# A change to a kernel

A Trainium2 kernel in raw Bass. Each change is traced through the code before it is run; then its result is given, and at the end why.

## The inputs

From the reference program:

~~~python
D_MODEL = 1024
BATCH = 1
SEQ = 256
DEPTH = 2
CTX_LEN = 256
GRID_W = 64
EPS = 1e-6
N_MOD = 6
HEAD_DIM = 64
ATTN_WIDTH = D_MODEL // 2
N_HEADS = ATTN_WIDTH // HEAD_DIM
N_KV_HEADS = 2
Q_PER_KV = N_HEADS // N_KV_HEADS
ROPE_THETA = 10000.0
ATTN_BLOCK = 128
SSD_WIDTH = D_MODEL - ATTN_WIDTH
SSD_HEAD_DIM = 64
SSD_HEADS = SSD_WIDTH // SSD_HEAD_DIM
SSD_GROUPS = 2
HEADS_PER_GROUP = SSD_HEADS // SSD_GROUPS
D_STATE = 128
CONV_WIDTH = 5
SSD_CHUNK = 128
D_FF = -(-8 * D_MODEL // (3 * 256)) * 256
Q_DIM = N_HEADS * HEAD_DIM
KV_DIM = N_KV_HEADS * HEAD_DIM
BC_DIM = SSD_GROUPS * D_STATE
XBC_DIM = SSD_WIDTH + 2 * BC_DIM
IN_DIM = Q_DIM + 2 * KV_DIM + SSD_WIDTH + XBC_DIM + SSD_HEADS
IN_SPLITS = (Q_DIM, Q_DIM + KV_DIM, Q_DIM + 2 * KV_DIM, Q_DIM + 2 * KV_DIM + SSD_WIDTH,
             Q_DIM + 2 * KV_DIM + SSD_WIDTH + XBC_DIM)
N_HEADS_2 = D_MODEL // HEAD_DIM
N_KV_HEADS_2 = 4
GROUP = N_HEADS_2 // N_KV_HEADS_2
RMS_EPS = 1e-6
NEG_INF = -1e30
def setup_inputs(seed=0):
    out = dict(first_inputs(seed))
    for name, value in second_inputs(seed + 1).items():
        if name != "x":
            out[name + "_2"] = value
    return out
def setup_inputs(seed=0):
    import zlib
    import numpy as np
    out = dict(_drawn_inputs(seed))
    spreads = {}
    factors = {'q_norm': 8.0,
     'k_norm': 8.0,
     'conv_b': 3.399,
     'd_skip': 2.742,
     'attn_gain_2': 3.714,
     'b_ada_2': 3.697,
     'kv_gain_2': 8.0,
     'b_kv_ada_2': 8.0,
     'cmp_pe_k_2': 5.642}
    for name, (base, spread) in spreads.items():
        noise = np.random.default_rng([zlib.crc32(name.encode()), seed]).standard_normal(out[name].shape)
        drawn = base * np.exp(spread * noise) if base else spread * noise
        out[name] = jnp.asarray(drawn.astype(out[name].dtype))
    for name, factor in factors.items():
        out[name] = (out[name] * factor).astype(out[name].dtype)
    return out
~~~

## The kernel

This version passes the check below. Parts that the changes do not touch are left out, as marked.

~~~python
import math
import numpy as np
import concourse.bass as bass
from concourse import mybir
# ... lines 5 to 10 stand in the diff
P = 128
D = 1024
KD = D // P
T = 256
NT = T // P
EPS = 1e-6
NEG = -1e30
TAKEN = -3e38
HD = 64
LAT, CTX = 0, 1
# ... lines 21 to 25 left out
FCOL = 256
NEXP = 8
# ... lines 28 to 31 left out
class Engine:
    def __init__(self, nc, engine, name):
        self.e, self.sem, self.n, self.met = engine, nc.alloc_semaphore(name), 0, {}
    def now(self):
        return (self.sem, self.n)
    def wait(self, *marks):
        for sem, value in marks:
            if value > self.met.get(sem.name, 0):
                self.e.wait_ge(sem, value)
                self.met[sem.name] = value
    def op(self, f, *a, after=(), **k):
        self.wait(*after, self.now())
        return self.free(f, *a, **k)
    def free(self, f, *a, **k):
        f(*a, **k).then_inc(self.sem, 1)
        self.n += 1
        return self.now()
class Slot:
    def __init__(self, nc, name, ap):
        self.ap, self.sem, self.n, self.reader = ap, nc.alloc_semaphore(name), 0, None
def bc(ap, axis, n):
    shape = list(ap.shape)
    return ap.unsqueeze(axis).broadcast_to(shape[:axis] + [n] + shape[axis:])
def constants():
    p = np.arange(P)
    tri = (p[:, None] <= p[None, :]).astype(np.float32)
    c = {"ident": np.eye(P, dtype=np.float32), "ones": np.ones((P, P), np.float32)}
    c["tri"] = np.stack([tri, tri.T], 1)
    c["trineg"] = np.where(c["tri"] > 0, 0.0, NEG).astype(np.float32)
    pos = np.arange(T)
    fr = (np.float32(ROPE_THETA) ** (-np.arange(16, dtype=np.float32) / np.float32(16))).astype(np.float32)
    ang = np.concatenate([(pos // 64).astype(np.float32)[:, None] * fr, (pos % 64).astype(np.float32)[:, None] * fr], 1)
    cos, sin = np.cos(ang.astype(np.float64)), np.sin(ang.astype(np.float64))
    tab = np.stack([np.concatenate([cos, cos], 1), np.concatenate([-sin, sin], 1)], 1)
    c["axial"] = tab.reshape(NT, P, 2, HD).transpose(1, 0, 2, 3).astype(np.float32)
    inv = np.float32(1.0) / (np.float32(ROPE_THETA) ** (np.arange(0, HD, 2, dtype=np.float32) / np.float32(HD)))
    c["inv"] = np.broadcast_to(inv.astype(np.float32), (P, 32)).copy()
    key = np.arange(T)
    tok = (np.arange(NT)[None, :] * P + p[:, None])
    c["causal"] = np.where(key[None, None, :] <= tok[:, :, None], 0.0, NEG).astype(np.float32)
    end = np.arange(NCMP) * CMPS + CMPL - 1
    ok = end[None, None, :] <= tok[:, :, None]
    c["cmpmask"] = np.stack([np.where(ok, 0.0, NEG), ok], 2).astype(np.float32)
    c["iota"] = np.broadcast_to(np.arange(P, dtype=np.float32), (P, P)).copy()
    sel = np.zeros((2, 2, P), np.float32)
    sel[0, 0], sel[1, 1] = 1.0, 1.0
    c["sel"] = sel
    return c
def build(nc, i, out):
    sp = Engine(nc, nc.sync, "s_sp")
    pe = Engine(nc, nc.tensor, "s_pe")
    ve = Engine(nc, nc.vector, "s_ve")
    ac = Engine(nc, nc.scalar, "s_ac")
    po = Engine(nc, nc.gpsimd, "s_po")
# ... lines 86 to 104 stand in the diff
    const = {}
    s_par = nc.alloc_semaphore("s_par")
    par = [0]
    def param(dst, src):
        nc.scalar.dma_start(dst, src).then_inc(s_par, 16)
        par[0] += 16
    for name, arr in constants().items():
        flat = arr.reshape(arr.shape[0], -1)
        buf = sb("c_" + name, list(flat.shape))
        param(buf[:], nc.inline_tensor(flat, name="k_" + name).ap())
        const[name] = buf
# ... lines 116 to 122 left out
    ccol = sb("ccol", [P, 3, KD])
    cs = sb("cs", [P, KD, 4])
    gcol = sb("gcol", [P, 9, KD])
    for n, name in enumerate(["c", "c_ctx", "c_2"]):
        src = i[name] if name == "c_ctx" else i[name][0]
        param(ccol[:, n, :], src.rearrange("(p k) -> p k", k=KD))
    gains = [("norm_mix_pre", 0), ("norm_mix_pre", 1), ("norm_ffn_pre", 0), ("norm_ffn_pre", 1),
             ("attn_gain_2", 0), ("attn_gain_2", 1), ("ffn_gain_2", 0), ("ffn_gain_2", 1), ("kv_gain_2", None)]
    for n, (name, l) in enumerate(gains):
        src = i[name] if l is None else i[name][l]
        param(gcol[:, n, :], src.rearrange("(p k) -> p k", k=KD))
    qkn = sb("qkn", [P, 2, 2, HD])
    dtp = sb("dtp", [P, 2, 3, 2, 8])
    ssdn = sb("ssdn", [P, 512])
    for l in range(2):
# ... lines 138 to 143 left out
        taps = (xn, tmp)[l]
        param(taps[0:5, :], i["conv_w"][l])
        param(taps[5:6, :], i["conv_b"][l:l + 1])
    posi = sb("posi", [P, NT], I32)
    with nc.allow_non_contiguous_dma(reason="256 positions"):
        param(posi[:], i["positions_2"][0].rearrange("(t p) -> p t", p=P))
    wr = sb("wr", [P, KD, NEXP])
    param(wr[:], i["moe_w_router_2"][0].rearrange("(p k) e -> p k e", k=KD))
    w2 = sb("w2", [P, 2, 2, HD])
    pe16 = sb("pe16", [16, 2, P])
# ... lines 154 to 156 left out
    for s, name in ((LAT, "x"), (CTX, "ctx")):
        param(x[:, s], i[name][0].rearrange("(t p) d -> p t d", p=P))
    convp = sb("convp", [P, 2, KD, 6])
    col = sb("col", [P, 2, 3, 2, KD])
    st = sb("st", [P, 64])
    rope2 = sb("rope2", [P, NT, 2, HD])
# ... lines 163 to 169 left out
    def bank_for_pe(b):
        pe.wait(*bank_free[b])
        return psum[:, b, :]
    def read_by(b, *marks):
        bank_free[b] = list(marks)
    def load_rows(*pairs):
        ac.wait(ve.now(), ac.now())
        for dst, src in pairs:
            nc.scalar.dma_start(dst, src).then_inc(s_row, 16)
# ... lines 179 to 185 left out
    for l in range(2):
        bk = bank_for_pe(l)
        for k in range(KD):
            pe.free(t.transpose, bk[:, 6 * k:6 * k + 6], (xn, tmp)[l][0:6, k * P:(k + 1) * P], ident[0:6, 0:6])
        ve.op(v.tensor_copy, convp[:, l], bk[:, 0:48].rearrange("p (k j) -> p k j", j=6), after=[pe.now()])
        read_by(l, ve.now())
    pe2 = sb("pe2", [P, 2, 16])
# ... lines 193 to 197 left out
    tw = work[:, 0:512].rearrange("p (n t f) -> p n t f", n=8, t=NT)
    ang, kk, r, rc, m = (tw[:, n] for n in range(5))
    c1, c2 = 6.28125, float(np.float32(0.0019350052))
# ... lines 201 to 225 left out
    def fetch(slot, *pairs):
        if slot.reader:
            sp.wait(slot.reader)
        for dst, src in pairs:
            nc.sync.dma_start(dst, src).then_inc(slot.sem, 16)
            slot.n += 16
        return (slot.sem, slot.n)
# ... lines 233 to 243 left out
    def fetch_half(n):
# ... lines 245 to 250 left out
        nc.sync.dma_start(slot.ap[:].rearrange("p (k n) -> p k n", k=4),
                          wv[:, 4 * (n % 2):4 * (n % 2) + 4, j * 512:(j + 1) * 512]).then_inc(slot.sem, 16)
# ... lines 253 to 273 left out
    def modulations():
        load_bias(0)
        for q, ((name, w, b, nt, first, m), j) in enumerate(mod_tiles):
            u = q % NSTAGE
            rows_ = stage[0:m, u * 512:(u + 1) * 512]
            for half in range(2):
                n = 2 * q + half
                look_ahead(n + 1 if allow_ahead[0] else n)
                if half == 0:
# ... lines 283 to 286 left out
                for k in range(4):
                    if k == 0:
                        pe.wait((slot.sem, slot.n))
                        if half == 0:
                            pe.wait(*bank_free[7])
                    mm = t.matmul(psum[0:m, 7, :], cs[:, 4 * half + k, first:first + m], slot.ap[:, k * 512:(k + 1) * 512],
                                  start=(half == 0 and k == 0), stop=(half == 1 and k == 3))
                    if k == 3:
                        mm.then_inc(pe.sem, 1)
                        pe.n += 1
                        slot.reader = pe.now()
                        if half == 1:
                            summed = ve.op(v.tensor_tensor, rows_, rows_, psum[0:m, 7, :], ALU.add,
# ... lines 300 to 306 left out
    def fill(n):
        for _ in range(n):
# ... lines 309 to 320 left out
    def load_columns(job, m, *parts):
# ... lines 322 to 324 left out
        for which, blk, gain in parts:
            for s in range(m):
                for c, row in ((1, blk), (0, blk + 1)):
                    nc.gpsimd.dma_start(col[:, s, which, c, :], row_of[job][s, row * D:(row + 1) * D].rearrange(
                        "(p k) -> p k", k=KD)).then_inc(s_col, 16)
                    cols_n[0] += 16
        for which, blk, gain in parts:
            for s in range(m):
                c0 = col[:, s, which, 0, :]
                ve.op(v.scalar_tensor_tensor, c0, c0, 1.0, gcol[:, gain, :], ALU.add, ALU.mult, after=[(s_col, cols_n[0])])
# ... lines 335 to 338 left out
    def next_gate(u):
        if grow_of and len([1 for x_ in asked if x_[1] == u]) == 0:
# ... lines 341 to 344 left out
            nc.gpsimd.dma_start(grow[:, u, :], row_of[job][s, blk * D:(blk + 1) * D].partition_broadcast(P)).then_inc(s_grow[u], 16)
# ... lines 346 to 348 left out
    def take_gate():
        _, u = asked[0]
        return grow[:, u, :], (s_grow[u], grow_n[u])
    def gate_read():
        _, u = asked.pop(0)
        grow_free[u] = ve.now()
        next_gate(u)
    def rstd(dst, n, width):
        m_ = st[:, 48:48 + width]
        ve.op(v.tensor_scalar, m_, dst, 1.0 / n, EPS, ALU.mult, ALU.add, after=[ac.now()])
        ac.op(a.activation, dst, m_, ACT.Sqrt, after=[ve.now()])
        ve.op(v.reciprocal, dst, dst, after=[ac.now()])
        ve.op(v.tensor_tensor, m_, m_, dst, ALU.mult)
        ve.op(v.tensor_tensor, m_, m_, dst, ALU.mult)
        ve.op(v.tensor_scalar, m_, m_, -0.5, 1.5, ALU.mult, ALU.add)
        ve.op(v.tensor_tensor, dst, dst, m_, ALU.mult)
# ... lines 365 to 373 stand in the diff
                pe.wait(ac.now())
                for k in range(4):
                    pe.free(t.transpose, bk[:, k * P:(k + 1) * P], xn[:, 4 * half + k:D:KD], ident[:])
                for k in range(4):
                    kk_ = 4 * half + k
                    ve.op(v.tensor_scalar, XT[:, kk_, tt * P:(tt + 1) * P], bk[:, k * P:(k + 1) * P],
                          col[:, s, which, 0, kk_:kk_ + 1], col[:, s, which, 1, kk_:kk_ + 1],
                          ALU.mult, ALU.add, after=[pe.now()])
                read_by(half, ve.now())
    def cat_T():
        for tt in range(NT):
            for half in range(2):
                b = 4 + half
                bk = bank_for_pe(b)
                pe.wait(ve.now(), ac.now())
                for k in range(4):
                    pe.free(t.transpose, bk[:, k * P:(k + 1) * P], cat[:, tt, 4 * half + k:D:KD], ident[:])
                ve.op(v.tensor_copy, XT[:, 4 * half:4 * half + 4, tt * P:(tt + 1) * P],
                      bk.rearrange("p (k q) -> p k q", k=4), after=[pe.now()])
                read_by(b, ve.now())
    def product(w, c0, c1, sink, banks):
        wv = w.rearrange("(p k) n -> p k n", k=KD)
        nb = 0
        for c in range(c0, c1, 512):
            n = min(512, c1 - c)
            slot = w_slot()
            tile = slot.ap[:, 0:KD * n].rearrange("p (k n) -> p k n", k=KD)
            pe.wait(fetch(slot, (tile, wv[:, :, c:c + n])))
            pe.wait(ve.now())
            for tt in range(NT):
# ... lines 404 to 406 left out
                for k in range(KD):
                    mm = t.matmul(bk[:, 0:n], XT[:, k, tt * P:(tt + 1) * P], tile[:, k, :],
                                  start=(k == 0), stop=(k == KD - 1))
                mm.then_inc(pe.sem, 1)
# ... lines 411 to 413 left out
    def keep_in(buf):
        def sink(tt, c, n, b):
            if tt == 0:
                ac.op(a.activation, buf[:, tt, c:c + n], psum[:, b, 0:n], ACT.Copy, after=[pe.now()])
                read_by(b, ac.now())
            else:
                ve.op(v.tensor_copy, buf[:, tt, c:c + n], psum[:, b, 0:n], after=[pe.now()])
                read_by(b, ve.now())
        return sink
    def add_normed(s, n):
        g, there = take_gate()
        ve.op(v.tensor_tensor, g, g, prow[:, n, :], ALU.mult, after=[(s_row, rows[0]), there])
# ... lines 426 to 452 stand in the diff
    hb = work[:, 512:1024].rearrange("p (t n) -> p t n", t=NT)
    hT = work[:, 1024:2048].rearrange("p (a k q) -> p a k q", a=2, k=2)
    moe_y = cat[:]
    def hold(engine, sem, value):
        if not isinstance(value, int) or value > 0:
            engine.wait_ge(sem, value)
    def open_slots():
        settle()
        ws, ds = [w_slots[(ring["w"] + u) % 2] for u in range(2)], [d_slots[(ring["d"] + u) % 2] for u in range(2)]
        for s in ws + ds:
            if s.reader:
                sp.wait(s.reader)
        return ws, ds
    def close_slots(ws, ds, total):
        ring["w"] += total
        ring["d"] += total
        for u in range(2):
            steps_u = (total + 1 - u) // 2
            ws[u].n += 32 * steps_u
# ... lines 472 to 482 stand in the diff
            return (i_ - u) * (per // 2) + (n0[u] + per)
# ... lines 484 to 499 stand in the diff
            a.activation(sg[:, tt, :], psum[:, 4 + tt, 0:FCOL], ACT.Silu).then_inc(fs["silu"], 1)
        def hidden(i_, tt):
            hold(v, fs["silu"], value("silu", 2, i_, tt + 1))
            hold(v, fs["tr"], value("tr", 2, i_, tt - 1))
            v.tensor_tensor(hb[:, tt, :], sg[:, tt, :], psum[:, 4 + tt, FCOL:512], ALU.mult).then_inc(fs["h"], 1)
        def turn(i_, u, tt):
            hold(t, fs["h"], value("h", 2, i_, tt + 1))
            hold(t, fs["ev"], value("ev", 2, i_, tt - 1))
            for k in range(2):
                mm = t.transpose(psum[:, 6 + tt, k * P:(k + 1) * P], hb[:, tt, k:FCOL:2], ident[:])
# ... lines 510 to 554 stand in the diff
        gv = [w.rearrange("(p k) n -> p k n", k=KD) for w in (wg, wu)]
        dv = wd.rearrange("(i p k) n -> p i k n", p=P, k=2)
        ffn(FDENSE // FCOL, lambda c, i_: gv[c][:, :, bass.ds(i_ * FCOL, FCOL)],
            lambda i_: dv[:, bass.ds(i_, 1)].rearrange("p i k n -> p (i k) n"))
    def heads_T(src, tt, heads, dst, offset):
        for h0 in range(0, heads, 4):
            n = min(4, heads - h0)
            b = 4 + (h0 // 4) % 2
            bk = bank_for_pe(b)
            pe.wait(ve.now(), ac.now())
            for h in range(n):
                pe.free(t.transpose, bk[0:HD, h * P:(h + 1) * P], src[:, (h0 + h) * HD:(h0 + h + 1) * HD], ident[:])
            ac.op(a.activation, dst[0:HD, h0:h0 + n, offset + tt * P:offset + (tt + 1) * P],
                  bk[0:HD, 0:n * P].rearrange("p (h q) -> p h q", h=n), ACT.Copy, after=[pe.now()])
            read_by(b, ac.now())
    def rope(src, heads, cos, sin):
        d = src.rearrange("p (h f) -> p h f", f=HD)
        o = tmp[:, 0:heads * HD].rearrange("p (h f) -> p h f", f=HD)
# ... lines 573 to 575 left out
        ve.op(v.tensor_tensor, d, d, o, ALU.add)
    Pm = work[:, 0:1536].rearrange("p (a n) -> p a n", a=3)
    PT = work[:, 1536:2560].rearrange("p (a n) -> p a n", a=2)
    msum = st[:, 16:40]
    def attention(heads, per_kv, qT, kT, keys, vals, bias, finish):
# ... lines 581 to 585 left out
        def scores(u):
            tt, h = units[u]
            nk, buf = keys(tt), u % 3
            sbank = (0, 1, 6)[buf]
# ... lines 590 to 592 left out
            mx = msum[:, buf:buf + 1]
            sm = msum[:, 3 + 8 * ((u // 8) % 2) + u % 8:][:, 0:1]
            p_ = Pm[:, buf, 0:nk]
            free = [turned[u - 3]] if u >= 3 else []
            if bias is None:
                ve.op(v.tensor_reduce, mx, bk[:, 0:nk], AX, ALU.max, after=[qk] + ([exp_of[u - 3]] if u >= 3 else []))
                m_ = ve.op(v.tensor_scalar, mx, mx, -0.125, None, ALU.mult)
                exp_of[u] = ac.op(a.activation, p_, bk[:, 0:nk], ACT.Exp, bias=mx, scale=0.125, accum_out=sm,
                                  after=[m_] + free + ([outs[u // 8 - 2]] if u // 8 >= 2 else []))
                read_by(sbank, exp_of[u])
            else:
                m_ = ve.op(v.scalar_tensor_tensor, p_, bk[:, 0:nk], 0.125, bias(tt)[:, 0:nk], ALU.mult, ALU.add,
# ... lines 605 to 607 left out
                exp_of[u] = ac.op(a.activation, p_, p_, ACT.Exp, bias=mx, scale=1.0, accum_out=sm,
# ... lines 609 to 618 left out
        def values(u):
# ... lines 620 to 624 left out
            for b in range(nk // P):
                mm = t.matmul(o[:, (h % 8) * HD:(h % 8 + 1) * HD], PT[:, par_, b * P:(b + 1) * P],
                              vals(h // per_kv, b), start=(b == 0), stop=(b == nk // P - 1))
            mm.then_inc(pe.sem, 1)
# ... lines 629 to 643 left out
    def into_cat(tt, h0, o, inv):
        ve.op(v.tensor_tensor, cat[:, tt, h0 * HD:(h0 + 8) * HD].rearrange("p (h f) -> p h f", f=HD),
              o, bc(inv, 2, HD), ALU.mult)
    proj = wide[:, 0:NT * IN1].rearrange("p (t n) -> p t n", t=NT)
    off = [0]
    def cut(n):
        off[0] += n
        return arena[:, off[0] - n:off[0]]
# ... lines 652 to 666 left out
    def ssd(l, s, with_y):
# ... lines 668 to 685 left out
        for tt in range(NT):
# ... lines 687 to 702 left out
        ac.op(a.activation, e_, e_, ACT.Exp, after=[ve.now()])
        ve.op(v.tensor_scalar, u_, e_, 1.0, None, ALU.add, after=[ac.now()])
        ac.op(a.activation, ln, u_, ACT.Ln, after=[ve.now()])
        ve.op(v.tensor_scalar, u_, u_, 1.0, None, ALU.subtract, after=[ac.now()])
# ... lines 707 to 725 left out
        for d in range(2):
            for n, tt in enumerate((0, 1) if d == 0 else (1, 0)):
                fresh = s == CTX and n == 0
                last = s == LAT and n == 1
# ... lines 730 to 742 left out
                xh = xtok[:, tt, :].rearrange("p (h f) -> p h f", f=HD)
# ... lines 744 to 796 left out
        if with_y:
            for tt in range(NT):
# ... lines 799 to 804 left out
                ss = st[:, tt:tt + 1]
# ... lines 806 to 808 left out
    def mixer_in(l, s):
        normed_T(s, 0)
        product(i["w_in"][l], 0, IN1, keep_in(proj), [0, 1, 2, 3])
        for tt in range(NT):
# ... lines 813 to 816 left out
            ss = st[:, 0:10]
# ... lines 818 to 871 left out
    for tt in range(NT):
# ... lines 873 to 881 left out
    for tt in range(NT):
# ... lines 883 to 899 left out
        for _ in range(TOPK // 8):
# ... lines 901 to 934 left out
    for tt in range(NT):
# ... lines 936 to 940 left out
    for n in range(2):
        for tt in range(NT):
# ... lines 943 to 950 left out
            lo = 1 if tt == 0 else 0
            ve.op(v.tensor_copy, win[HD:P, :, tt * P + lo - 1:(tt + 1) * P - 1], b3[HD:P, :, lo:P])
            read_by(2, ve.now())
        for c in range(16):
            ve.op(v.tensor_scalar, xw[:, c], win[:, :, 2 * c:2 * c + CMPS * (NCMP - 1) + 1:CMPS], pe2[:, n, c:c + 1], None,
                  ALU.add)
# ... lines 957 to 986 left out
    normed_T(LAT, 0)
    product(i["b_w_q_2"][0], 0, IN3, keep_in(projq), [0, 1, 2, 3])
    for tt in range(NT):
        rope(projq[:, tt, 0:1024], 16, rope2[:, tt, 0, :], rope2[:, tt, 1, :])
        heads_T(projq[:, tt, 0:1024], tt, 16, qT2, 0)
    ac.op(a.activation, gcf, projq[:, :, 1024:IN3], ACT.Exp, scale=-1.0, after=[ve.now()])
    ve.op(v.tensor_scalar, gcf, gcf, 1.0, None, ALU.add, after=[ac.now()])
    ve.op(v.reciprocal, gcf, gcf)
    for tt in range(NT):
# ... lines 996 to 1001 left out
        ve.op(v.tensor_scalar, pc, s3, 0.125, None, ALU.mult, after=[pe.now()])
        read_by(0, ve.now())
        ve.op(v.tensor_tensor, pc, pc, bc(cmpmask[:, tt, 0, :], 1, 16), ALU.add)
        ve.op(v.tensor_reduce, cmx[:, 0:16], pc, AX, ALU.max)
        ve.op(v.tensor_tensor, pc, pc, bc(cmx[:, 0:16], 2, NCMP), ALU.subtract)
        ac.op(a.activation, pc, pc, ACT.Exp, after=[ve.now()])
        ve.op(v.tensor_reduce, cmx[:, 16:32], pc, AX, ALU.add, after=[ac.now()])
# ... lines 1009 to 1028 left out
    def add_branch(branch):
        def finish(tt, h0, o, inv):
            ve.op(v.tensor_tensor, inv, inv, gcf[:, tt, 3 * h0 + branch:3 * h0 + branch + 22:3], ALU.mult)
            th = tmp[:, 0:512].rearrange("p (h f) -> p h f", f=HD)
            ve.op(v.tensor_tensor, th, o, bc(inv, 2, HD), ALU.mult)
            dst = cat[:, tt, h0 * HD:(h0 + 8) * HD]
            ve.op(v.tensor_tensor, dst, dst, tmp[:, 0:512], ALU.add)
# ... lines 1036 to 1039 left out
    project_out(i["b_w_out_2"][0])
    add_gated(acc_tile)
    normed_T(LAT, 1)
    load_rows((prow[:, 0, :], i["final_gain_2"].partition_broadcast(P)))
    off[0] = 0
    utok = cut(2 * D).rearrange("p (t n) -> p t n", t=NT)
    XTe = cut(D).rearrange("p (k q) -> p k q", k=KD)
    onehot = cut(256).rearrange("p (t q) -> p t q", t=NT)
# ... lines 1048 to 1053 stand in the diff
    top, topf, one, cnt = (cut(8) for _ in range(4))
    topi, full = sb("topi", [P, 8], U32), sb("full", [P, 1], I32)
    ve.op(v.memset, gate, 0.0)
    ve.op(v.memset, slot_of, -1.0)
    ve.op(v.memset, moe_y, 0.0)
    iota8, iotas = const["iota"][:, 0:8], const["iota"][:]
    for tt in range(NT):
        bk = bank_for_pe(4)
        pe.wait(ve.now())
        for k in range(KD):
            pe.free(t.matmul, bk[:, 0:NEXP], XT[:, k, tt * P:(tt + 1) * P], wr[:, k, :], start=(k == 0), stop=(k == KD - 1))
        ve.op(v.tensor_copy, one, bk[:, 0:NEXP], after=[pe.now()])
# ... lines 1066 to 1069 left out
        ve.op(v.tensor_tensor, top[:, 2:3], top[:, 1:2], top[:, 0:1], ALU.subtract)
        ac.op(a.activation, top[:, 3:4], top[:, 2:3], ACT.Exp, after=[ve.now()])
        ve.op(v.tensor_scalar, top[:, 4:5], top[:, 3:4], 1.0, None, ALU.add, after=[ac.now()])
# ... lines 1073 to 1077 left out
        ve.op(v.tensor_tensor, g8, g8, one, ALU.add)
        ve.op(v.tensor_scalar, m8_, iota8, topf[:, 0:1], None, ALU.is_equal)
        ve.op(v.tensor_scalar, one, iota8, topf[:, 1:2], None, ALU.is_equal)
        ve.op(v.tensor_tensor, m8_, m8_, one, ALU.add)
# ... lines 1082 to 1092 left out
    ve.op(v.tensor_scalar, slot_of[:, 0, :, 0:8], slot_of[:, 0, :, 0:8], 1.0, None, ALU.subtract)
    ve.op(v.tensor_scalar, slot_of[:, 1, :, 0:8], slot_of[:, 0, :, 0:8], float(P), None, ALU.subtract)
    ve.op(v.tensor_scalar, full[:], cnt[:, 0:1], float(P), None, ALU.is_gt)
    for tt in range(NT):
        for half in range(2):
            bk = bank_for_pe(5)
            for k in range(4):
                pe.free(t.transpose, bk[:, k * P:(k + 1) * P], XT[:, 4 * half + k, tt * P:(tt + 1) * P], ident[:])
            ve.op(v.tensor_copy, utok[:, tt, half * 512:(half + 1) * 512], bk, after=[pe.now()])
            read_by(5, ve.now())
# ... lines 1103 to 1109 stand in the diff
    s_start = nc.alloc_semaphore("s_start")
    nc.gpsimd.drain().then_inc(s_start, 1)
    for e_ in (pe, ve, ac):
        e_.wait((s_start, 1))
    meet()
# ... lines 1115 to 1123 stand in the diff
            def of(name, per, plus):
                return e * per + (base[name] + plus)
            def landed(n0, per, u, i_):
                return (e * steps + i_) * (per // 2) + (n0[u] + per - u * (per // 2))
# ... lines 1128 to 1146 stand in the diff
                a.wait_ge(fs["gu"], at("gu", i_, 1))
                a.wait_ge(fs["h"], at("h", i_, -1))
                a.activation(sg1[:, u, :], psum[:, 2 + u, 0:FCOL], ACT.Silu).then_inc(fs["silu"], 1)
            def hidden(i_, u):
                v.wait_ge(fs["silu"], at("silu", i_, 1))
                v.wait_ge(fs["tr"], at("tr", i_, -1))
                v.tensor_tensor(hb1[:, u, :], sg1[:, u, :], psum[:, 2 + u, FCOL:512], ALU.mult).then_inc(fs["h"], 1)
            def turn(i_, u):
                t.wait_ge(fs["h"], at("h", i_, 1))
                t.wait_ge(fs["ev"], at("ev", i_, -1))
                for k in range(2):
                    mm = t.transpose(psum[:, 4 + u, k * P:(k + 1) * P], hb1[:, u, k:FCOL:2], ident[:])
# ... lines 1159 to 1193 stand in the diff
                                      ALU.is_equal, ALU.mult)
            ins.then_inc(fs["gated"], 1)
            t.wait_ge(fs["gated"], of("gated", 1, 1))
            t.wait_ge(fs["xte"], of("xte", 2, 4))
            for tt in range(NT):
                mm = t.transpose(psum[:, 6, tt * P:(tt + 1) * P], gated[:, tt, :], ident[:])
            mm.then_inc(fs["scat_t"], 1)
            v.wait_ge(fs["scat_t"], of("scat_t", 1, 1))
            v.wait_ge(fs["back"], of("back", 4, 0))
            v.tensor_copy(scat, psum[:, 6, 0:256].rearrange("p (t q) -> p t q", t=NT)).then_inc(fs["scat"], 1)
            downs(steps - 1, 1, stop=True)
            a.wait_ge(fs["dn"], at("dn", steps, 0))
            a.wait_ge(fs["back"], of("back", 4, 0))
            for h in range(2):
                a.activation(yexp[:, h * 512:(h + 1) * 512], psum[:, h, :], ACT.Copy).then_inc(fs["yexp"], 1)
            t.wait_ge(fs["scat"], of("scat", 1, 1))
            for q in range(4):
                h, tt = q // 2, q % 2
                t.wait_ge(fs["yexp"], of("yexp", 2, h + 1))
                if q >= 2:
                    t.wait_ge(fs["ysum"], of("ysum", 4, q - 1))
                t.matmul(psum[:, 6 + tt, :], scat[:, tt, :], yexp[:, h * 512:(h + 1) * 512],
                         start=True, stop=True).then_inc(fs["back"], 1)
                v.wait_ge(fs["back"], of("back", 4, q + 1))
                v.wait_ge(fs["ysum"], of("ysum", 4, 0))
                y = moe_y[:, tt, h * 512:(h + 1) * 512]
                v.tensor_tensor(y, y, psum[:, 6 + tt, :], ALU.add).then_inc(fs["ysum"], 1)
        def gather(e, of):
            v.wait_ge(fs["xsum"], of("xsum", 2, 2))
            for tt in range(NT):
                ins = v.tensor_scalar(onehot[:, tt, :], iotas, slot_of[:, c, tt, bass.ds(e, 1)], None, ALU.is_equal)
            ins.then_inc(fs["onehot"], 1)
            t.wait_ge(fs["onehot"], of("onehot", 1, 2))
            t.wait_ge(fs["ysum"], of("ysum", 4, 0))
            for half in range(2):
                for k in range(4):
                    kk_ = 4 * half + k
                    for tt in range(NT):
                        mm = t.matmul(psum[:, 6 + half, k * P:(k + 1) * P], utok[:, tt, kk_ * P:(kk_ + 1) * P],
                                      onehot[:, tt, :], start=(tt == 0), stop=(tt == NT - 1))
                mm.then_inc(fs["xsum"], 1)
                a.wait_ge(fs["xsum"], of("xsum", 2, 3 + half))
                a.activation(XTe[:, 4 * half:4 * half + 4, :], psum[:, 6 + half, :].rearrange("p (k q) -> p k q", k=4),
                             ACT.Copy).then_inc(fs["xte"], 1)
        gather(0, lambda name, per, plus: base[name] + plus - (per if name != "ysum" else 0))
# ... lines 1239 to 1246 stand in the diff
        close_slots(ws, ds, total)
        for e_ in (nc.tensor, nc.vector, nc.scalar):
            e_.wait_ge(fs["ysum"], fn["ysum"])
            e_.wait_ge(fs["xte"], fn["xte"])
    moe(0)
    for e_ in (nc.tensor, nc.vector, nc.scalar, nc.sync, nc.gpsimd):
        e_.wait_ge(ve.sem, ve.n)
    overfull = nc.values_load(full[0:1, 0:1], min_val=0, max_val=1)
    with nc.If(overfull > 0):
        moe(1)
    add_gated(lambda tt: moe_y[:, tt, :])
    s_out = nc.alloc_semaphore("s_out")
# ... lines 1259 to 1265 stand in the diff
        nc.sync.wait_ge(ve.sem, ve.n)
        nc.sync.dma_start(ov[:, tt, :], cat[:, tt, :]).then_inc(s_out, 16)
    nc.sync.wait_ge(s_out, 16 * NT)
NAMES = ["x", "c", "ctx", "c_ctx", "w_mod", "b_mod", "norm_mix_pre", "norm_mix_post", "norm_ffn_pre",
         "norm_ffn_post", "w_in", "q_norm", "k_norm", "conv_w", "conv_b", "dt_bias_fwd", "dt_bias_bwd",
         "a_log_fwd", "a_log_bwd", "d_skip", "ssd_norm", "w_out", "w_gate", "w_up", "w_down", "c_2",
         "positions_2", "attn_gain_2", "ffn_gain_2", "w_ada_2", "b_ada_2", "a_w_in_2", "a_w_out_2",
# ... lines 1273 to 1276 left out
def kernel(**inputs):
# ... lines 1278 to 1283 left out
    for name in NAMES:
        a = _np.ascontiguousarray(inputs[name])
        arrays["in_" + name] = a
        args[name] = nc.dram_tensor("in_" + name, a.shape, _mybir.dt.from_np(a.dtype), kind="ExternalInput").ap()
    out = nc.dram_tensor("out", (1, T, D), F32, kind="ExternalOutput").ap()
# ... lines 1289 to 1291 left out
~~~

## The check

Each version is built for the chip and then run in the instruction-level simulator with its race detector on. The run must end, and the outputs must be finite and agree with the reference within bounds. A version can fail by a data race, a semaphore race, a deadlock, NaN or inf, wrong values, a read of memory that it has not written, or a refusal by the build. The simulator fills memory that was never written with NaN and refuses most reads of bytes that still belong to an earlier tile. The race detector takes semaphore waits and drains, with what follows from them, as order. Queue order serves between TensorE's matmuls and transposes, except in the row-tile case below; on another engine it does not order a compute instruction's write after an earlier compute instruction's read, whatever the distance. It also counts as data races, when nothing orders them, two engines on one PSUM bank and 32-partition quadrant, reads included; two matmuls from different row tiles of one tiling mode into one bank and quadrant; and two Pool instructions in which different Q7 cores both read or both write the same 16 partitions, the cores being counted from each operand's start partition. A wait on an engine's compute instruction covers its earlier compute instructions. Most reads of SBUF or PSUM bytes last written under another tensor's name are refused, padding included.

## Change 1, to the kernel above

~~~diff
--- before.py
+++ after.py
@@ -5,6 +5,7 @@
 F32 = mybir.dt.float32
 I32 = mybir.dt.int32
 U32 = mybir.dt.uint32
+F32R = mybir.dt.float32r
 ALU = mybir.AluOpType
 ACT = mybir.ActivationFunctionType
 AX = mybir.AxisListType.X
@@ -86,19 +87,27 @@
     v, a, t = nc.vector, nc.scalar, nc.tensor
     def sb(name, shape, dt=F32):
         return nc.alloc_sbuf_tensor(name, shape, dt)
+    views = {}
+    def sb_r(name, shape):
+        buf = sb(name, shape)
+        start = nc.sbuf_base - 4 * int(np.prod(shape[1:]))
+        views[buf.name] = nc.alloc_sbuf_tensor_at(name + "_r", shape, F32R, offset=start)
+        return buf
+    def one_pass(ap):
+        return bass.AP(tensor=views[ap.tensor.name], offset=ap.offset, ap=ap.ap)
     x = sb("x", [P, 2, NT, D])
-    wide = sb("wide", [P, 5216])
-    XT = sb("XT", [P, KD, T])
-    cat = sb("cat", [P, NT, D])
+    wide = sb_r("wide", [P, 5216])
+    XT = sb_r("XT", [P, KD, T])
+    cat = sb_r("cat", [P, NT, D])
     stage = sb("stage", [2, 3 * 512])
     grow = sb("grow", [P, 2, D])
     prow = sb("prow", [P, 2, D])
-    xn = sb("xn", [P, D])
-    tmp = sb("tmp", [P, D])
-    arena = sb("arena", [P, 11904])
-    work = sb("work", [P, 3072])
-    w_slots = [Slot(nc, f"s_w{s}", sb(f"wslot{s}", [P, 4096])) for s in range(2)]
-    d_slots = [Slot(nc, f"s_d{s}", sb(f"dslot{s}", [P, 2048])) for s in range(2)]
+    scratch = sb_r("scratch", [P, 2 * D])
+    xn, tmp = scratch[:, 0:D], scratch[:, D:2 * D]
+    arena = sb_r("arena", [P, 11904])
+    work = sb_r("work", [P, 3072])
+    w_slots = [Slot(nc, f"s_w{s}", sb_r(f"wslot{s}", [P, 4096])) for s in range(2)]
+    d_slots = [Slot(nc, f"s_d{s}", sb_r(f"dslot{s}", [P, 2048])) for s in range(2)]
     ring = {"w": 0, "d": 0}
     psum = nc.alloc_psum_tensor("psum", [P, 8, 512], F32)
     bank_free = [[] for _ in range(8)]
@@ -365,9 +374,9 @@
     def normed_T(s, which):
         for tt in range(NT):
             ss = st[:, tt:tt + 1]
-            ac.op(a.activation, xn[:], x[:, s, tt, :], ACT.Square, accum_out=ss, after=[ve.now(), pe.now()])
+            ac.op(a.activation, xn, x[:, s, tt, :], ACT.Square, accum_out=ss, after=[ve.now(), pe.now()])
             rstd(ss, D, 1)
-            ac.op(a.activation, xn[:], x[:, s, tt, :], ACT.Copy, scale=ss, after=[ve.now()])
+            ac.op(a.activation, xn, x[:, s, tt, :], ACT.Copy, scale=ss, after=[ve.now()])
             fill(3)
             for half in range(2):
                 bk = bank_for_pe(half)
@@ -426,27 +435,28 @@
         for tt in range(NT):
             acc = acc_tile(tt)
             ss = st[:, tt:tt + 1]
-            ac.op(a.activation, xn[:], acc, ACT.Square, accum_out=ss, after=[ve.now(), pe.now()])
+            ac.op(a.activation, xn, acc, ACT.Square, accum_out=ss, after=[ve.now(), pe.now()])
             rstd(ss, D, 1)
-            ve.op(v.scalar_tensor_tensor, tmp[:], acc, ss, g, ALU.mult, ALU.mult, after=[pe.now()])
+            ve.op(v.scalar_tensor_tensor, tmp, acc, ss, g, ALU.mult, ALU.mult, after=[pe.now()])
             for b in (2 * tt, 2 * tt + 1):
                 read_by(b, ve.now(), ac.now())
-            ve.op(v.tensor_tensor, x[:, s, tt, :], x[:, s, tt, :], tmp[:], ALU.add)
+            ve.op(v.tensor_tensor, x[:, s, tt, :], x[:, s, tt, :], tmp, ALU.add)
         gate_read()
     def add_gated(source):
         g, there = take_gate()
         for tt in range(NT):
-            ve.op(v.tensor_tensor, tmp[:], source(tt), g, ALU.mult, after=[pe.now(), there])
+            ve.op(v.tensor_tensor, tmp, source(tt), g, ALU.mult, after=[pe.now(), there])
             for b in (2 * tt, 2 * tt + 1):
                 read_by(b, ve.now())
-            ve.op(v.tensor_tensor, x[:, LAT, tt, :], x[:, LAT, tt, :], tmp[:], ALU.add)
+            ve.op(v.tensor_tensor, x[:, LAT, tt, :], x[:, LAT, tt, :], tmp, ALU.add)
         gate_read()
     def project_out(w):
         cat_T()
         product(w, 0, D, lambda tt, c, n, b: None, [0, 2, 1, 3])
     def acc_tile(tt):
         return psum[:, 2 * tt:2 * tt + 2, :].rearrange("p b n -> p (b n)")
-    names = ["gu", "silu", "h", "tr", "ev", "dn"]
+    names = ["gu", "silu", "h", "tr", "eh", "ev", "dn", "wh", "wl", "dh", "dl"]
+    w_late = [Slot(nc, f"s_v{u}", w_slots[u].ap) for u in range(2)]
     fs = {n: nc.alloc_semaphore("s_f" + n) for n in names}
     fn = dict.fromkeys(names, 0)
     sg = work[:, 0:512].rearrange("p (t n) -> p t n", t=NT)
@@ -472,11 +482,26 @@
             ds[u].n += 16 * steps_u
             ws[u].reader = (fs["gu"], fn["gu"])
             ds[u].reader = (fs["dn"], fn["dn"])
+    def products3(out_, hi, lo, w_hi, w_lo, start, stop):
+        hi, lo, w_hi, w_lo = (one_pass(z) for z in (hi, lo, w_hi, w_lo))
+        t.matmul(out_, hi, w_hi, start=start, stop=False)
+        t.matmul(out_, hi, w_lo, start=False, stop=False)
+        return t.matmul(out_, lo, w_hi, start=False, stop=stop)
+    def high(hi, src):
+        return v.tensor_copy(one_pass(hi), src)
+    def low(lo, src, hi):
+        return v.tensor_tensor(one_pass(lo), src, one_pass(hi), ALU.subtract)
     def ffn(steps, gate_up, down):
         meet()
         base = dict(fn)
         ws, ds = open_slots()
-        wn, dn_ = [s.n for s in ws], [s.n for s in ds]
+        wn, dn_, wn2 = [s.n for s in ws], [s.n for s in ds], [s.n for s in w_late]
+        wl_ = [w_late[w_slots.index(s)] for s in ws]
+        wn2 = [s.n for s in wl_]
+        w_hi = [arena[:, 0:4096], arena[:, 4096:8192]]
+        d_hi = [arena[:, 8192:10240], cat[:].rearrange("p t n -> p (t n)")]
+        x_hi = scratch[:].rearrange("p (k q) -> p k q", k=KD)
+        hl = work[:, 2048:3072].rearrange("p (a k q) -> p a k q", a=2, k=2)
         def value(name, per, i_, plus):
             return i_ * per + (base[name] + plus)
         def landed(n0, per, u, i_):
@@ -484,16 +509,33 @@
         def load(i_, u):
             hold(nc.sync, fs["gu"], value("gu", 2, i_, -2))
             tile = ws[u].ap[:].rearrange("p (k c n) -> p k c n", k=KD, c=2)
-            for c in range(2):
-                nc.sync.dma_start(tile[:, :, c, :], gate_up(c, i_)).then_inc(ws[u].sem, 16)
+            for half, sem in ((0, ws[u].sem), (1, wl_[u].sem)):
+                for c in range(2):
+                    nc.sync.dma_start(tile[:, 4 * half:4 * half + 4, c, :],
+                                      gate_up(c, i_)[:, 4 * half:4 * half + 4]).then_inc(sem, 16)
             hold(nc.sync, fs["dn"], value("dn", 1, i_, -1))
             nc.sync.dma_start(ds[u].ap[:].rearrange("p (k n) -> p k n", k=2), down(i_)).then_inc(ds[u].sem, 16)
+        def split_w(i_, u, half):
+            hold(v, (ws[u], wl_[u])[half].sem, landed((wn, wn2)[half], 32, u, i_))
+            hold(v, fs["gu"], value("gu", 2, i_, -2))
+            lo, hi = ws[u].ap[:, half * 2048:(half + 1) * 2048], w_hi[u][:, half * 2048:(half + 1) * 2048]
+            high(hi, lo).then_inc(fs["wh"], 1)
+            hold(v, fs["wh"], value("wh", 2, i_, half + 1))
+            low(lo, lo, hi).then_inc(fs["wl"], 1)
+        def split_d(i_, u):
+            hold(v, ds[u].sem, landed(dn_, 16, u, i_))
+            hold(v, fs["dn"], value("dn", 1, i_, -1))
+            high(d_hi[u], ds[u].ap[:]).then_inc(fs["dh"], 1)
+            hold(v, fs["dh"], value("dh", 1, i_, 1))
+            low(ds[u].ap[:], ds[u].ap[:], d_hi[u]).then_inc(fs["dl"], 1)
         def up(i_, u, tt):
-            hold(t, ws[u].sem, landed(wn, 32, u, i_))
             hold(t, fs["h"], value("h", 2, i_, tt - 1))
             for k in range(KD):
-                mm = t.matmul(psum[:, 4 + tt, :], XT[:, k, tt * P:(tt + 1) * P],
-                              ws[u].ap[:, k * 512:(k + 1) * 512], start=(k == 0), stop=(k == KD - 1))
+                if k % 4 == 0:
+                    hold(t, fs["wl"], value("wl", 2, i_, k // 4 + 1))
+                cols = slice(k * 512, (k + 1) * 512)
+                mm = products3(psum[:, 4 + tt, :], x_hi[:, k, tt * P:(tt + 1) * P], XT[:, k, tt * P:(tt + 1) * P],
+                               w_hi[u][:, cols], ws[u].ap[:, cols], k == 0, k == KD - 1)
             mm.then_inc(fs["gu"], 1)
             hold(a, fs["gu"], value("gu", 2, i_, tt + 1))
             hold(a, fs["h"], value("h", 2, i_, tt - 1))
@@ -510,45 +552,61 @@
             mm.then_inc(fs["tr"], 1)
             hold(v, fs["tr"], value("tr", 2, i_, tt + 1))
             hold(v, fs["dn"], value("dn", 1, i_, -1))
-            v.tensor_copy(hT[:, u, :, tt * P:(tt + 1) * P],
-                          psum[:, 6 + tt, 0:256].rearrange("p (k q) -> p k q", k=2)).then_inc(fs["ev"], 1)
+            src = psum[:, 6 + tt, 0:256].rearrange("p (k q) -> p k q", k=2)
+            hi, lo = (z[:, u, :, tt * P:(tt + 1) * P] for z in (hT, hl))
+            high(hi, src).then_inc(fs["eh"], 1)
+            hold(v, fs["eh"], value("eh", 2, i_, tt + 1))
+            low(lo, src, hi).then_inc(fs["ev"], 1)
         def downs(i_, u, start, stop):
-            hold(t, ds[u].sem, landed(dn_, 16, u, i_))
+            hold(t, fs["dl"], value("dl", 1, i_, 1))
             hold(t, fs["ev"], value("ev", 2, i_, 2))
             for tt in range(NT):
                 for k in range(2):
                     for h in range(2):
-                        mm = t.matmul(psum[:, 2 * tt + h, :], hT[:, u, k, tt * P:(tt + 1) * P],
-                                      ds[u].ap[:, k * D + h * 512:k * D + (h + 1) * 512],
-                                      start=start and k == 0, stop=stop and k == 1)
+                        cols, q = slice(k * D + h * 512, k * D + (h + 1) * 512), slice(tt * P, (tt + 1) * P)
+                        mm = products3(psum[:, 2 * tt + h, :], hT[:, u, k, q], hl[:, u, k, q], d_hi[u][:, cols],
+                                       ds[u].ap[:, cols], start and k == 0, stop and k == 1)
             mm.then_inc(fs["dn"], 1)
-        def step(i_, u):
-            load(i_, u)
+        def step(i_, u, ahead_=True):
             up(i_, u, 0)
             if not isinstance(i_, int) or i_ > 0:
                 turn(i_ - 1, 1 - u, 1)
+            if ahead_:
+                load(i_ + 1, 1 - u)
+                split_w(i_ + 1, 1 - u, 0)
             hidden(i_, 0)
+            split_d(i_, u)
             up(i_, u, 1)
+            if ahead_:
+                split_w(i_ + 1, 1 - u, 1)
             hidden(i_, 1)
             turn(i_, u, 0)
+        ve.op(high, x_hi, XT[:])
+        ve.op(low, XT[:], XT[:], x_hi)
+        pe.wait(ve.now())
+        load(0, 0)
+        split_w(0, 0, 0)
+        split_w(0, 0, 1)
         step(0, 0)
         step(1, 1)
         downs(0, 0, True, False)
-        pairs = (steps - 2) // 2
+        pairs = (steps - 3) // 2
         with nc.Fori(0, pairs) as r:
             for u in range(2):
                 step(r * 2 + (2 + u), u)
                 downs(r * 2 + (1 + u), 1 - u, False, False)
-        last = 2 + 2 * pairs
-        if last < steps:
-            step(last, 0)
-            downs(last - 1, 1, False, False)
+        for last in range(2 + 2 * pairs, steps):
+            step(last, last % 2, last < steps - 1)
+            downs(last - 1, (last - 1) % 2, False, False)
         turn(steps - 1, (steps - 1) % 2, 1)
         downs(steps - 1, (steps - 1) % 2, False, True)
-        for n in ("gu", "silu", "h", "tr", "ev"):
+        for n in ("gu", "silu", "h", "tr", "eh", "ev", "wh", "wl"):
             fn[n] += 2 * steps
-        fn["dn"] += steps
+        for n in ("dn", "dh", "dl"):
+            fn[n] += steps
         close_slots(ws, ds, steps)
+        for u in range(2):
+            wl_[u].n += 32 * ((steps + 1 - u) // 2)
         for e_ in (pe, ve, ac):
             e_.wait((fs["dn"], fn["dn"]), (fs["ev"], fn["ev"]))
     def dense(wg, wu, wd):
@@ -1048,6 +1106,9 @@
     gated = cut(256).rearrange("p (t q) -> p t q", t=NT)
     scat = cut(256).rearrange("p (t q) -> p t q", t=NT)
     yexp = cut(D)
+    w_hi = [cut(2048) for _ in range(2)]
+    d_hi = [wide[:, 2048 * u:2048 * (u + 1)] for u in range(2)]
+    xe_hi, xe_lo = (cut(512).rearrange("p (k q) -> p k q", k=4) for _ in range(2))
     gate = cut(2 * 9).rearrange("p (t e) -> p t e", t=NT)
     slot_of = cut(4 * 9).rearrange("p (c t e) -> p c t e", c=2, t=NT)
     member = cut(16).rearrange("p (t e) -> p t e", t=NT)
@@ -1103,7 +1164,7 @@
     gv = [i[n][0].rearrange("e (p k) n -> p e k n", k=KD) for n in ("moe_w_gate_2", "moe_w_up_2")]
     dv = i["moe_w_down_2"][0].rearrange("e (i p k) n -> p (e i) k n", p=P, k=2)
     steps = FEXP // FCOL
-    for n in ("onehot", "xsum", "xte", "gated", "scat_t", "scat", "yexp", "back", "ysum"):
+    for n in ("xh", "xl", "onehot", "xsum", "xte", "gated", "scat_t", "scat", "yexp", "back", "ysum"):
         fs[n] = nc.alloc_semaphore("s_m" + n)
         nc.gpsimd.sem_inc(fs[n], 1)
         fn[n] = 1
@@ -1115,9 +1176,11 @@
     def moe(c):
         base = dict(fn)
         ws, ds = open_slots()
-        wn, dn_ = [s.n for s in ws], [s.n for s in ds]
+        wl_ = [w_late[w_slots.index(s)] for s in ws]
+        wn, dn_, wn2 = [s.n for s in ws], [s.n for s in ds], [s.n for s in wl_]
         sg1, hb1 = sg, hb
         hT1 = hT[:, :, :, 0:P]
+        hl1 = work[:, 2048:2560].rearrange("p (a k q) -> p a k q", a=2, k=2)
         def run(e):
             def at(name, i_, plus):
                 return e * steps + i_ + (base[name] + plus)
@@ -1128,19 +1191,46 @@
             def load(i_, u):
                 nc.sync.wait_ge(fs["gu"], at("gu", i_, -1))
                 tile = ws[u].ap[:].rearrange("p (k c n) -> p k c n", k=KD, c=2)
-                for g in range(2):
-                    src = gv[g][:, bass.ds(e, 1), :, bass.ds(i_ * FCOL, FCOL)].rearrange("p e k n -> p (e k) n")
-                    nc.sync.dma_start(tile[:, :, g, :], src).then_inc(ws[u].sem, 16)
+                for half, sem in ((0, ws[u].sem), (1, wl_[u].sem)):
+                    ks = slice(4 * half, 4 * half + 4)
+                    for g in range(2):
+                        src = gv[g][:, bass.ds(e, 1), ks, bass.ds(i_ * FCOL, FCOL)].rearrange("p e k n -> p (e k) n")
+                        nc.sync.dma_start(tile[:, ks, g, :], src).then_inc(sem, 16)
+            def split_w(i_, u):
+                v.wait_ge(wl_[u].sem, landed(wn2, 32, u, i_))
+                v.wait_ge(fs["gu"], at("gu", i_, -1))
+                lo = ws[u].ap[:, 2048:4096]
+                high(w_hi[u], lo).then_inc(fs["wh"], 1)
+                v.wait_ge(fs["wh"], e * (steps - 1) + i_ + base["wh"])
+                low(lo, lo, w_hi[u]).then_inc(fs["wl"], 1)
+            def split_d(i_, u):
+                v.wait_ge(ds[u].sem, landed(dn_, 16, u, i_))
+                v.wait_ge(fs["dn"], at("dn", i_, -1))
+                high(d_hi[u], ds[u].ap[:]).then_inc(fs["dh"], 1)
+                v.wait_ge(fs["dh"], at("dh", i_, 1))
+                low(ds[u].ap[:], ds[u].ap[:], d_hi[u]).then_inc(fs["dl"], 1)
             def load_down(i_, u):
                 nc.sync.wait_ge(fs["dn"], at("dn", i_, -1))
                 nc.sync.dma_start(ds[u].ap[:].rearrange("p (k n) -> p k n", k=2),
                                   dv[:, bass.ds(e * steps + i_, 1)].rearrange("p i k n -> p (i k) n")).then_inc(ds[u].sem, 16)
             def up(i_, u):
+                whole = isinstance(i_, int) and i_ == 0
+                t.wait_ge(fs["h"], at("h", i_, -1))
+                if whole:
+                    t.wait_ge(fs["xte"], of("xte", 2, 2))
                 t.wait_ge(ws[u].sem, landed(wn, 32, u, i_))
-                t.wait_ge(fs["h"], at("h", i_, -1))
-                if isinstance(i_, int) and i_ == 0:
-                    t.wait_ge(fs["xte"], of("xte", 2, 2))
                 for k in range(KD):
+                    if k == 4 and whole:
+                        t.wait_ge(wl_[u].sem, landed(wn2, 32, u, i_))
+                    if k == 4 and not whole:
+                        t.wait_ge(fs["wl"], e * (steps - 1) + i_ + base["wl"])
+                        if isinstance(i_, int) and i_ == 1:
+                            t.wait_ge(fs["xl"], of("xl", 1, 1))
+                    if k >= 4 and not whole:
+                        cols, half = slice(k * 512, (k + 1) * 512), slice((k - 4) * 512, (k - 3) * 512)
+                        mm = products3(psum[:, 2 + u, :], xe_hi[:, k - 4, :], xe_lo[:, k - 4, :], w_hi[u][:, half],
+                                       ws[u].ap[:, cols], False, k == KD - 1)
+                        continue
                     mm = t.matmul(psum[:, 2 + u, :], XTe[:, k, :], ws[u].ap[:, k * 512:(k + 1) * 512],
                                   start=(k == 0), stop=(k == KD - 1))
                 mm.then_inc(fs["gu"], 1)
@@ -1159,35 +1249,54 @@
                 mm.then_inc(fs["tr"], 1)
                 v.wait_ge(fs["tr"], at("tr", i_, 1))
                 v.wait_ge(fs["dn"], at("dn", i_, -1))
-                v.tensor_copy(hT1[:, u], psum[:, 4 + u, 0:256].rearrange("p (k q) -> p k q", k=2)).then_inc(fs["ev"], 1)
+                src = psum[:, 4 + u, 0:256].rearrange("p (k q) -> p k q", k=2)
+                high(hT1[:, u], src).then_inc(fs["eh"], 1)
+                v.wait_ge(fs["eh"], at("eh", i_, 1))
+                low(hl1[:, u], src, hT1[:, u]).then_inc(fs["ev"], 1)
             def downs(i_, u, start=False, stop=False):
-                t.wait_ge(ds[u].sem, landed(dn_, 16, u, i_))
+                t.wait_ge(fs["dl"], at("dl", i_, 1))
                 t.wait_ge(fs["ev"], at("ev", i_, 1))
                 if start:
                     t.wait_ge(fs["yexp"], of("yexp", 2, 0))
                 for k in range(2):
                     for h in range(2):
-                        mm = t.matmul(psum[:, h, :], hT1[:, u, k, :], ds[u].ap[:, k * D + h * 512:k * D + (h + 1) * 512],
-                                      start=start and k == 0, stop=stop and k == 1)
+                        cols = slice(k * D + h * 512, k * D + (h + 1) * 512)
+                        mm = products3(psum[:, h, :], hT1[:, u, k, :], hl1[:, u, k, :], d_hi[u][:, cols], ds[u].ap[:, cols],
+                                       start and k == 0, stop and k == 1)
                 mm.then_inc(fs["dn"], 1)
-            def step(i_, u):
-                load(i_, u)
+            def step(i_, u, ahead_=True):
+                if not isinstance(i_, int) or i_ > 1:
+                    split_d(i_ - 2, u)
                 up(i_, u)
+                if ahead_:
+                    load(i_ + 1, 1 - u)
                 if not isinstance(i_, int) or i_ > 0:
                     load_down(i_ - 1, 1 - u)
                     turn(i_ - 1, 1 - u)
+                elif isinstance(i_, int):
+                    v.wait_ge(fs["xte"], of("xte", 2, 2))
+                    high(xe_hi, XTe[:, 4:8]).then_inc(fs["xh"], 1)
+                    v.wait_ge(fs["xh"], of("xh", 1, 1))
+                    low(xe_lo, XTe[:, 4:8], xe_hi).then_inc(fs["xl"], 1)
                 hidden(i_, u)
+                if ahead_:
+                    split_w(i_ + 1, 1 - u)
                 if not isinstance(i_, int) or i_ > 1:
                     downs(i_ - 2, u, start=isinstance(i_, int) and i_ == 2)
+            load(0, 0)
             for i_ in range(4):
                 step(i_, i_ % 2)
-            with nc.Fori(0, (steps - 4) // 2) as r:
+            with nc.Fori(0, (steps - 6) // 2) as r:
                 for u in range(2):
                     step(r * 2 + (4 + u), u)
+            for i_ in (steps - 2, steps - 1):
+                step(i_, i_ % 2, i_ < steps - 1)
             load_down(steps - 1, 1)
+            split_d(steps - 2, 0)
             gather(e + 1, of)
             turn(steps - 1, 1)
             downs(steps - 2, 0)
+            split_d(steps - 1, 1)
             v.wait_ge(fs["scat_t"], of("scat_t", 1, 0))
             for tt in range(NT):
                 ins = v.tensor_scalar(gated[:, tt, :], iotas, slot_of[:, c, tt, bass.ds(e, 1)], gate[:, tt, bass.ds(e, 1)],
@@ -1239,8 +1348,12 @@
         with nc.Fori(0, NEXP) as e:
             run(e)
         total = NEXP * steps
-        for n in ("gu", "silu", "h", "tr", "ev", "dn"):
+        for n in ("gu", "silu", "h", "tr", "eh", "ev", "dn", "dh", "dl"):
             fn[n] += total
+        for n, count in (("wh", total - NEXP), ("wl", total - NEXP), ("xh", NEXP), ("xl", NEXP)):
+            fn[n] += count
+        for u in range(2):
+            wl_[u].n += 16 * total
         for n, per, more in (("onehot", 1, 1), ("xsum", 2, 2), ("xte", 2, 2), ("gated", 1, 0), ("scat_t", 1, 0),
                              ("scat", 1, 0), ("yexp", 2, 0), ("back", 4, 0), ("ysum", 4, 0)):
             fn[n] += per * NEXP + more
@@ -1259,7 +1372,7 @@
     ov = out[0].rearrange("(t p) d -> p t d", p=P)
     for tt in range(NT):
         ss = st[:, tt:tt + 1]
-        ac.op(a.activation, xn[:], x[:, LAT, tt, :], ACT.Square, accum_out=ss, after=[ve.now()])
+        ac.op(a.activation, xn, x[:, LAT, tt, :], ACT.Square, accum_out=ss, after=[ve.now()])
         rstd(ss, D, 1)
         ve.op(v.scalar_tensor_tensor, cat[:, tt, :], x[:, LAT, tt, :], ss, prow[:, 0, :], ALU.mult, ALU.mult,
               after=[(s_row, rows[0])])
~~~

### Trace

1. Hunks in order.
- Names: `F32R` is added.
- Allocation: `sb_r` gives `wide`, `XT`, `cat`, `scratch`, `arena`, `work` and the w/d slots a second float32r tensor at the same address. `xn` and `tmp` become halves of `scratch`.
- `normed_T`, `add_normed`, `add_gated` and the output: `xn[:]`/`tmp[:]` become `xn`/`tmp`.
- Semaphores: `eh`, `wh`, `wl`, `dh`, `dl`, the pair `w_late` (`s_v0`, `s_v1`), and later `xh`, `xl`.
- `ffn`: three-product matmuls, `split_w`, `split_d`, loads one step ahead, new trip counts. High parts sit in `arena` 0:10240, `cat` and `scratch`; `hl` in `work` 2048:3072.
- moe: `w_hi`, `xe_hi`, `xe_lo` cut from `arena`, `d_hi` in `wide`, `hl1` in `work`. Half of each gate/up tile but an expert's first is split, and the totals are updated.

2. Space and views. `xn` + `tmp` were 2 x 1024 words and `scratch` is 2048, so nothing grows. Each view starts at `nc.sbuf_base - 4 * prod(shape[1:])`. The sizes, such as 20864 and 47616 bytes, are multiples of 32, so a 32-byte-rounded bump pointer ends at the buffer's end. Whether the builder allows the aliasing is not in the printed lines. The moe cuts reach 2048+1024+256+256+256+1024 = 4864, plus 4096 plus 1024 = 9984, plus some small cuts, under 11904.

3. Do any bytes get read under the wrong name? `split_w` reads `lo` under the slot name (DMA wrote it), writes `w_hi` as `_r`, reads it back through `one_pass`, and writes the slot as `_r`. `products3` reads all four operands as `_r`. The next DMA rewrites the slot under the plain name before `high` reads it. `XT` is read plain by both `high` and `low`, then only as `_r`; `normed_T` or `cat_T` rewrites it plain. In moe, k < 4 and the whole step 0 read slot and `XTe` plain, written by DMA and ACT; k >= 4 of later steps reads `_r`. `hT` and `hl` are written and read as `_r`. The names match.

4. ffn trip counts. Assuming `FDENSE` is 2816 (`D_FF`), there are 11 steps. `pairs` = 4, the loop runs steps 2 to 9, and `range(10, 11)` runs step 10 with `ahead_` False. Loads cover 0, then 1 to 10: each once. An even count would leave two trailing steps, also covered.

5. ffn slots. `load(i)` waits `gu` >= base+2i-2, which is both `up(i-2)` calls finished; these waited on `wl` of i-2, so DVE's in-place write is ordered too. `landed` for i=2, u=0 is 32+n0+32 = n0+64, matching two DMAs of 16 per half per load on each of the two semaphores. `split_w(i)` overwrites `w_hi[u]` after the same `gu` count. The first half gives `wh` = 2i+1 and the second 2i+2, the order in which DVE issues them. PE waits `wl` 2i+1 at k=0 and 2i+2 at k=4, where columns pass 2048. No slot reuse escapes.

6. Could running ahead deadlock? In step i, SP's `load(i+1)` issues the weights after `gu` 2i, then blocks on `dn` i, which `downs(i-1)` supplies after step i. DVE in step i needs weights i+1, already issued before that block, and down tile i, whose wait is `dn` i-1 from `downs(i-2)`, earlier on PE. PE's `up(i,·)` needs splits made in step i-1. `downs(i-1)` needs `dl` i and `ev` 2i, both queued on DVE by the middle of step i. Step 0 has `load(0,0)` and its splits in front. No cycle forms.

7. ffn evacuation. `high` reads bank 6+tt, then `low` reads it again and only `low` raises `ev`. `turn` waits `ev` 2i+tt-1, the previous `low` of that bank, before writing it. `eh` rises in order (i,0), (i,1), (i+1,0), matching 2i+tt+1. `hT[u]` and `hl[u]` are overwritten after `dn` i-1. Bank use stays ordered.

8. ffn totals. `wh`, `wl`, `eh` rise by 22; `dh`, `dl` by 11; `w_late` by 32 per load. At the end pe, ve and ac wait on `dn` and `ev`, so later plain writes of `scratch`, `arena` and `cat` by those engines follow the last reads. Entry relies on `meet()`, whose body is left out; so are any Pool writes to `arena` and the order of state kept there.

9. moe loads. `load(i+1)` in step i waits `gu` = e*steps+i+base, so `up(i-1)` on that slot is done. `load(0,0)` waits for one less than all earlier ups, freeing slot 0. For i=1, u=1, e=0, `landed` is 16+n0+32-16 = n0+32. `w_late` ends at 16*total per slot, equal to 32 for half the steps.

10. moe split counts. `split_w` runs for i = 1 to steps-1, so `wh` is e*(steps-1)+i and totals `total - NEXP`: consistent. `split_d(i-2)` at step i covers 0 to steps-3, then steps-2 and steps-1 follow at the end, in order for `dh`. Its DMA comes from `load_down(i-2)` in step i-1, waiting `dn` for `downs(i-4)`, issued in step i-2. That precedes it on PE.

11. Is `xe_hi` overwritten under the previous expert's readers? DVE waits `xte` of this expert: base 1, target 1+2e+2. ACT raised it after `xsum`, which PE issued after the previous expert's ups; the Trainium skill says MATMULs start and complete in program order on TensorE. The next `XTe` write follows `xsum`, after `onehot`, after DVE's `low`. PE waits `xl` = e+2, meeting the seeded 1 plus e+1 increments. Covered.

12. moe tail. Steps 0-3, `(steps-6)//2` pairs, then steps-2 and steps-1 without a load ahead: every even count of at least 8 is covered. `FEXP` is left out. Banks 4+u are rewritten by `turn(i)` after `ev` counts `low(i-2)`. `downs(steps-1)` has its `dl` from `split_d(steps-1, 1)`, queued before `gated`.

13. Operands and numbers. DVE subtracts take at most one PSUM input; SBUF inputs all start at partition 0. The three products drop only lo*lo, so the error stays small if a float32r write rounds; the Trainium skill does not say how it rounds. Start flags clear each bank once per chain.

14. Forecast: a pass is likely. The riskiest new access is DVE's in-place `low` on a weight slot that DMA refills; `hold(nc.sync, fs["gu"], value("gu", 2, i_, -2))`, with PE's `wl` wait before it, closes it. The remaining doubt is builder rules for aliased float32r tensors, and unseen users of `arena`.

Verdict before the run: it passes the check (chance of passing: 76 in 100).

### Result

The version passed the check.

## Why change 1 passed

A near version read memory that it had not written, or went out of bounds:

~~~text
RuntimeError: Attempt to read data for sbuf tensor scratch_r_52 (id: 17) accessed memory that's potentially conflicting with
  - scratch (line 90, 
~~~

From that version to this one (the hunks that bear on the fault; 8 others are left out):

~~~diff
--- before.py
+++ after.py
@@ -490,5 +489,7 @@
         return t.matmul(out_, lo, w_hi, start=False, stop=stop)
     def high(hi, src):
-        return v.tensor_scalar(hi.bitcast(U32), src.bitcast(U32), HIGH, None, ALU.bitwise_and)
+        return v.tensor_copy(one_pass(hi), src)
+    def low(lo, src, hi):
+        return v.tensor_tensor(one_pass(lo), src, one_pass(hi), ALU.subtract)
     def ffn(steps, gate_up, down):
         meet()
@@ -582,5 +583,5 @@
             turn(i_, u, 0)
         ve.op(high, x_hi, XT[:])
-        ve.op(v.tensor_tensor, XT[:], XT[:], x_hi, ALU.subtract)
+        ve.op(low, XT[:], XT[:], x_hi)
         pe.wait(ve.now())
         load(0, 0)
~~~

The easiest place to break is the name under which bytes are written. `sb_r` lays a float32r tensor over each buffer, and `products3` reads all four operands through `one_pass`, so under the `_r` names. The rule, from the check, is that most reads of bytes last written under another tensor's name are refused.

Here `high` is `v.tensor_copy(one_pass(hi), src)` and `low` is `v.tensor_tensor(one_pass(lo), src, one_pass(hi), ALU.subtract)`. Both therefore write the `_r` names, and `low` reads the high part back under the name that wrote it. The plain reads, as `XT[:]` and `ds[u].ap[:]`, come before the in-place `_r` write.

The near version shows what these lines prevent. There `high` wrote `hi.bitcast(U32)`, which stays under the plain tensor, and the subtract wrote plain `XT[:]`. Its message names a read of `scratch_r` that conflicts with `scratch`. In `ffn`, `x_hi` is a view of `scratch`, written by `ve.op(high, x_hi, XT[:])`. The reader is likely the first matmul of `products3` in `up`; the message does not print the reading instruction. By the same rule the plain low writes would also have been refused when read as `_r` (not run). Both versions address the same bytes, so the refusal concerns naming in the checker.

The trace in hindsight. The forecast was right. Step 3 decided it: it follows writer and reader names through the slots, `w_hi`, `XT`, `hT` and `hl`. It does not spell out `x_hi` in `scratch`, the pair of the near version's message, though its rule covers it.

The recounts hold: 11 steps with `pairs` = 4, `landed` = n0+64, `wh` up by 22, cuts of 9984, `xl` = e+2. Step 12 reads as if steps-2 also ran without a load ahead; `step(i_, i_ % 2, i_ < steps - 1)` leaves only steps-1 without one, as step 10 has it. 

Step 2 left open whether the builder allows aliased float32r tensors; the pass settles that. Step 8 rested on the unprinted body of `meet()` and unseen `arena` users, and step 12 on the unprinted `FEXP`; the run shows no failure there. How float32r rounds on a chip stays open. Step 14 named the slot refill as the riskiest access, while the near run broke on names.

To carry over. When a change lays a second tensor of another dtype over a buffer, check for each read that the last write of those bytes went through the same tensor name, since a bitcast of the plain tensor still writes under the plain name.
